# A change to a kernel

A Trainium2 kernel in raw Bass. Each change is traced through the code before it is run; then its result is given, and at the end why.

## The inputs

From the reference program:

~~~python
D_MODEL = 1024
BATCH = 1
SEQ = 256
DEPTH = 2
N_MIXERS = 2
SB_HEADS = 16
SB_HEAD_DIM = D_MODEL // SB_HEADS
SB_BLOCK = 128
RET_HEADS = 4
RET_QK_DIM = D_MODEL // RET_HEADS
RET_V_DIM = 2 * D_MODEL // RET_HEADS
RET_CHUNK = 128
ROPE_BASE = 10000.0
MLP_HIDDEN = 4 * D_MODEL
RMS_EPS = 1e-6
GN_EPS = 1e-6
N_SB_LAYERS = (DEPTH + N_MIXERS - 1) // N_MIXERS
N_RET_LAYERS = DEPTH // N_MIXERS
F32 = jnp.float32
DEPTH_2 = 1
N_META = 16
BLOCK = 128
PAD = BLOCK - N_META
EPS = 1e-6
NEG_INF = -1e30
H_A = 8
DK_A = 128
DV_A = 128
CONV_K = 4
CHUNK = 64
H_B = 8
DH_B = 128
FORGET_BIAS = 2.0
N_KEYS = 128
N_EXPERTS = N_KEYS * N_KEYS
H_P = 8
D_QP = 256
TOPK = 16
PEER_BLOCK = 256
A_QK = H_A * DK_A
A_V = H_A * DV_A
B_W = H_B * DH_B
BRANCH_W = A_V
CONV_CH = 2 * A_QK + A_V
IN_SIZES = (CONV_CH, A_V, H_A, H_A, 3 * B_W, H_B, 2 * D_MODEL)
IN_COLS = 2 * A_QK + 2 * A_V + 2 * H_A + 3 * B_W + H_B + 2 * D_MODEL
_drawn_inputs = setup_inputs
def setup_inputs(seed=0):
    out = dict(first_inputs(seed))
    for name, value in second_inputs(seed + 1).items():
        if name != "x":
            out[name + "_2"] = value
    return out
def setup_inputs(seed=0):
    import zlib
    import numpy as np
    out = dict(_drawn_inputs(seed))
    spreads = {}
    factors = {'norm_mix_2': 4.606,
     'o_norm_a_2': 8.0,
     'q_norm_b_2': 8.0,
     'k_norm_b_2': 8.0,
     'f_bias_2': 4.861,
     'norm_ffn_2': 8.0,
     'peer_wq_2': 4.04,
     'peer_sub_keys_2': 3.98,
     'expert_u_2': 4.446,
     'expert_v_2': 4.003}
    for name, (base, spread) in spreads.items():
        noise = np.random.default_rng([zlib.crc32(name.encode()), seed]).standard_normal(out[name].shape)
        drawn = base * np.exp(spread * noise) if base else spread * noise
        out[name] = jnp.asarray(drawn.astype(out[name].dtype))
    for name, factor in factors.items():
        out[name] = (out[name] * factor).astype(out[name].dtype)
    return out
~~~

## The kernel

This version passes the check below. Parts that the changes do not touch are left out, as marked.

~~~python
from contextlib import ExitStack
import numpy as np
import concourse.bass as bass
from concourse import mybir
F32 = mybir.dt.float32
F32R = mybir.dt.float32r
I32 = mybir.dt.int32
U32 = mybir.dt.uint32
ALU = mybir.AluOpType
ACT = mybir.ActivationFunctionType
AX = mybir.AxisListType.X
P = 128
D = 1024
KD = D // P
S = 256
NT = S // P
META = 16
SM = META + S
# ... lines 19 to 21 left out
H2, DH = 8, 128
# ... lines 23 to 29 left out
SLOTS = 2
PARTS = 2
# ... lines 32 to 43 left out
AT_ONCE = ("ident", "ones", "from_here", "g_mix0", "g_mix1", "g_mlp0", "g_mlp1", "g_mixer", "g_peer_cols")
# ... lines 45 to 59 left out
    at = np.cumsum([0, CONV_CH, D, H2, H2, CONV_CH, H2, 2 * D])
# ... lines 61 to 76 left out
    where, at = {}, 0
# ... lines 78 to 81 left out
def shape_constants():
# ... lines 83 to 85 left out
    c["ones"] = np.ones((P, P))
    c["from_here"] = (p >= f)
    before = (p < f)
    c["sb_keep"] = np.concatenate([before, np.ones((P, P)), before], 1)
# ... lines 90 to 128 left out
        self.sem, self.start, self.total = nc.alloc_semaphore(name), {}, 0
# ... lines 130 to 132 left out
    def at(self, stage, k):
        return self.start[stage] + k
class Steps:
    def __init__(self, nc, name):
        self.sem, self.n = nc.alloc_semaphore(name), 0
# ... lines 138 to 143 left out
        self.name, self.first, self.n = name, first, n
COLS = (("mlp_up0", 16), ("ret_qk", 8), ("mlp_up1", 16), ("conv", 12), ("branch_b", 4), ("queries", 8))
STREAM = (("sb_v", 4), ("sb_qk", 8), ("sb_out", 4), ("mlp_up0", 16), ("mlp_down0", 16), ("ret_qk", 8), ("ret_vg", 16),
          ("ret_out", 8), ("mlp_up1", 16), ("mlp_down1", 16), ("conv", 12), ("fa_qkv", 12), ("delta_z", 4),
          ("gates", 8), ("branch_a", 4), ("branch_b", 4), ("mix_out", 4), ("queries", 8))
N_BLOCKS = sum(n for _, n in STREAM)
# ... lines 150 to 157 left out
CONV_FILLS = range(0, 3)
DELTA_POINTS = ([i for i in range(26) if i not in (2, 12, 16, 18, 25)], [0, 1, 3, 4, 5, 6, 7, 8, 11, 14, 17, 20, 21, 22, 23, 24])
FILL_AT = {(g, p): len(CONV_FILLS) + sum(len(x) for x in DELTA_POINTS[:g]) + i for g in range(2) for i, p in enumerate(DELTA_POINTS[g])}
BETWEEN_FILLS = range(40, 48)
BRANCH_FILLS = range(48, 56)
PUT = ("ret_qk",)
# ... lines 164 to 182 left out
class Program:
# ... lines 184 to 196 left out
        for name, (rows, at, n) in self.where[group].items():
            self.C[name] = t[0:rows, at:at + n]
        return t
    def memory(self):
        nc = self.nc
        self.top = self.most = (nc.sbuf_base + 63) // 32 * 32
        self.C = {}
# ... lines 204 to 206 left out
        self.w_hi = [self.place(f"weights_hi{s}", [P, BLK], F32R) for s in range(SLOTS)]
        self.w_lo = [self.place(f"weights_lo{s}", [P, BLK], F32R) for s in range(SLOTS)]
# ... lines 209 to 224 left out
        self.t_now = self.place_constants("now")
# ... lines 226 to 251 left out
        self.ret_qk = self.place("ret_qk", [P, 16, S])
# ... lines 253 to 281 left out
        at = self.top
# ... lines 283 to 298 left out
        at = self.top
        self.fa_sq = self.place("fa_sq", [P, 2, H2, SM])
        after_sq, self.top = self.top, at
        self.branch = [[self.place(f"branch_{n}0", [P, KD, S], F32R) for n in ("hi", "lo")]]
        self.top = max(self.top, after_sq, after_delta)
        at = self.top
        self.branch.append([self.place(f"branch_{n}1", [P, KD, SM], F32R) for n in ("hi", "lo")])
# ... lines 306 to 327 left out
        self.index = self.place("index", [P, UNITS, TOPK], I32)
# ... lines 329 to 342 left out
    def signals(self):
# ... lines 344 to 355 left out
        self.lo_made = nc.alloc_semaphore("block_lo_made")
# ... lines 357 to 360 left out
        self.st, at = {}, 0
# ... lines 362 to 364 left out
        self.freed_v, self.freed_a = s("cols_banks_freed_by_vector"), s("cols_banks_freed_by_scalar")
        self.cols_done_v, self.cols_done_a = s("cols_made_by_vector"), s("cols_made_by_scalar")
        for name, n in COLS:
            if name != "branch_b":
                self.freed_a.plan(name, n // 2 if name in PUT else n)
            if name in PUT or name == "queries":
                self.freed_v.plan(name, n // 2 if name in PUT else n)
            if name in ("mlp_up0", "mlp_up1", "conv", "branch_b"):
# ... lines 373 to 401 left out
        self.turned, self.turned_hi, self.turned_lo = s("pieces_turned"), s("pieces_hi_made"), s("pieces_lo_made")
# ... lines 403 to 406 left out
        (self.sb_log, self.sb_kept, self.sb_capped, self.sb_out_hi) = (
            nc.alloc_semaphore("sb_" + n) for n in ("log_made", "kept", "capped", "out_hi"))
# ... lines 409 to 418 left out
        (self.small_hi_made, self.small_lo_made, self.small_done, self.lam_exp_b, self.lam_exp_a, self.lam_y, self.lam_soft,
         self.lam_cum, self.lam_eg, self.lam_tail, self.lam_ready, self.tok_turned, self.tok_ready) = (
            nc.alloc_semaphore(n) for n in (
# ... lines 422 to 445 left out
        self.branch_lo = nc.alloc_semaphore("branch_lo_made")
# ... lines 447 to 451 left out
        (self.indexed, self.neg_top, self.gate_exp, self.dots, self.gelu, self.coefs, self.diags, self.added, self.final) = (
            nc.alloc_semaphore(n) for n in ("indices", "neg_top", "gate_exp", "dots", "gelu", "coefs", "diagonals", "rows_added",
# ... lines 454 to 456 left out
    def bank(self, b, width=BANK):
        return self.psum[:, b * BANK:b * BANK + width]
    def banks(self, first, n, width=BANK):
        return self.psum[:, first * BANK:(first + n) * BANK].rearrange("p (b n) -> p b n", b=n)[:, :, 0:width]
    def sync_blocks(self):
        w, own = self.ins["weights"], N_BLOCKS - AHEAD
        for b in range(own):
# ... lines 464 to 467 left out
            if b >= SLOTS:
                self.sp.wait_ge(self.lo_made, PARTS * (b - SLOTS + 1))
# ... lines 470 to 480 left out
    def scalar_split(self, b):
        if b >= N_BLOCKS:
            return
        n = BLK // PARTS
# ... lines 485 to 488 left out
        for p in range(PARTS):
            f = slice(p * n, (p + 1) * n)
            self.act.activation(self.w_hi[b % SLOTS][:, f], raw[:, f], ACT.Copy).then_inc(self.hi_made, 1)
    def vector_split(self, b):
        if b >= N_BLOCKS:
            return
        n = BLK // PARTS
        for p in range(PARTS):
            f = slice(p * n, (p + 1) * n)
            self.dve.wait_ge(self.hi_made, PARTS * b + p + 1)
            self.dve.tensor_tensor(self.w_lo[b % SLOTS][:, f], self.landing(b)[0][:, f], self.w_hi[b % SLOTS][:, f],
                                   ALU.subtract).then_inc(self.lo_made, 1)
    def vector_split_rest(self, b):
        f = slice(BLK // PARTS, BLK)
        self.dve.wait_ge(self.hi_made, PARTS * (b + 1))
        self.dve.tensor_tensor(self.w_lo[b % SLOTS][:, f], self.landing(b)[0][:, f], self.w_hi[b % SLOTS][:, f],
                               ALU.subtract).then_inc(self.lo_made, PARTS)
    def gpsimd_split_first(self, b):
        f = slice(0, BLK // PARTS)
        self.pool.wait_ge(self.hi_made, PARTS * b + 1)
        self.pool.tensor_tensor(self.w_lo[b % SLOTS][:, f], self.landing(b)[0][:, f], self.w_hi[b % SLOTS][:, f],
                                ALU.subtract).then_inc(self.lo_by_pool, 1)
    def product(self, out, w, x, first, last):
        (wh, wl), (xh, xl) = w, x
        self.pe.matmul(out, wh, xh, start=first, stop=False)
        self.pe.matmul(out, wh, xl, start=False, stop=False)
        return self.pe.matmul(out, wl, xh, start=False, stop=last)
    def cols_freed(self, name, s):
# ... lines 517 to 523 stand in the diff
            b = st.first + s
            pe.wait_ge(self.lo_made, PARTS * (b + 1))
            if s >= 4:
# ... lines 527 to 533 stand in the diff
                        pe.wait_ge(self.turned_lo.sem, self.turned_lo.at(turned, k + 1))
                    mm = self.product(out[:, sub, :], [y[:, k, f] for y in w],
                                      (xh[:, k, 0:width], xl[:, k, 0:width]), k == 0, k == KD - 1)
            mm.then_inc(self.blocks_read, 1)
    def cols_bank(self, name, s, width):
        if width > S:
            return self.banks(2 * (s % 4), 2, width)
        return self.bank(COLS_BANKS.get(name, 0) + s % 4).rearrange("p (two n) -> p two n", two=2)
    def rows_bank(self, name, u, t):
        return self.bank(ROWS_BANKS.get(name, 4) + 2 * (u % 2) + t)
    def tensor_rows(self, name, n_k, x, turned=None, ready=None, between=None):
        pe, st, halves = self.pe, self.st[name], HALVES[name]
        per_half = n_k // ROWS_K
        for u in range(halves):
            for kb in range(per_half):
                b = st.first + u * per_half + kb
                last = u == halves - 1 and kb == per_half - 1
                if between and (u, kb) == (1, 2):
                    between()
                if last and turned:
                    pe.wait_ge(self.rows_done.sem, self.rows_done.at(name, NT * u))
                    for k in range(KD // 2):
                        for t in range(NT):
                            tr = self.turn_h(turned, k, t)
                        tr.then_inc(self.turned.sem, 1)
                pe.wait_ge(self.lo_made, PARTS * (b + 1))
                if ready and u == 0:
                    pe.wait_ge(*ready(kb))
                w = [y[b % SLOTS][:, :].rearrange("p (k n) -> p k n", k=ROWS_K) for y in (self.w_hi, self.w_lo)]
                for t in range(NT):
                    if kb == 0 and u >= 2:
                        pe.wait_ge(self.rows_done.sem, self.rows_done.at(name, NT * (u - 2) + t + 1))
                    for k in range(ROWS_K):
                        kk = kb * ROWS_K + k
                        mm = self.product(self.rows_bank(name, u, t), [y[:, kk, t * P:(t + 1) * P] for y in x],
# ... lines 569 to 603 left out
    def scalar_rows(self, name, turned=None, gain=None):
        st = self.st[name]
# ... lines 606 to 611 left out
    def vector_rows(self, name, n_k, evac, turned=None, gain=None):
        st, halves = self.st[name], HALVES[name]
# ... lines 614 to 640 left out
    def scalar_turned(self, name, gain, k0, k1):
        for k in range(k0, k1):
            self.act.wait_ge(self.turned.sem, self.turned.at(name, k + 1))
            self.act.activation(self.x[0][:, k, 0:S], self.turned_bank(name, k), ACT.Copy, scale=gain[:, k:k + 1]).then_inc(self.turned_hi.sem, 1)
    def vector_turned(self, name, gain, k0, k1):
        for k in range(k0, k1):
# ... lines 647 to 655 left out
    def scalar_put(self, name, dst, width):
        st = self.st[name]
        for s in range(st.n):
            self.act.wait_ge(self.blocks_read, st.first + s + 1)
            self.scalar_split(st.first + s + SLOTS)
            if s % 2 == 1:
                self.act.activation(dst[:, 2 * s:2 * s + 2, :], self.cols_bank(name, s, width), ACT.Copy).then_inc(self.freed_a.sem, 1)
    def vector_put(self, name, dst, width):
        st = self.st[name]
        for s in range(st.n):
            self.dve.wait_ge(self.blocks_read, st.first + s + 1)
            self.vector_split(st.first + s + SLOTS)
            if s % 2 == 0:
                self.dve.tensor_copy(dst[:, 2 * s:2 * s + 2, :], self.cols_bank(name, s, width)).then_inc(self.freed_v.sem, 1)
# ... lines 670 to 708 left out
    def tensor_stick(self):
# ... lines 710 to 717 left out
        for t in range(NT):
            mm = pe.matmul(self.bank(0)[:, t * P:(t + 1) * P], self.C["ones"][:, :], self.diag_root[t][:, :], start=True, stop=True)
# ... lines 720 to 741 left out
    def tensor_stick_block(self, i, part):
        pe, sub, key = self.pe, part % 2, part // 2
        b = self.st["sb_qk"].first + 2 * i + key
        if sub == 0:
            pe.wait_ge(self.lo_made, PARTS * (b + 1))
            if i:
                pe.wait_ge(self.sb_put_k if key else self.sb_put_q, i)
        w = [y[b % SLOTS][:, :].rearrange("p (k n) -> p k n", k=KD) for y in (self.w_hi, self.w_lo)]
        f = slice(sub * P, (sub + 1) * P)
        out = self.bank(4 + key)[:, sub * S:(sub + 1) * S]
        for k in range(KD):
            mm = self.product(out, [y[:, k, f] for y in w], [y[:, k, 0:S] for y in self.x], k == 0, k == KD - 1)
        if sub:
            mm.then_inc(self.blocks_read, 1)
    def tensor_stick_out(self, kb, part):
        pe, t, u = self.pe, part % 2, part // 2
        b = self.st["sb_out"].first + 2 * kb + u
        if t == 0:
            pe.wait_ge(self.lo_made, PARTS * (b + 1))
# ... lines 761 to 765 left out
        w = [y[b % SLOTS][:, :].rearrange("p (k n) -> p k n", k=ROWS_K) for y in (self.w_hi, self.w_lo)]
        for k in range(ROWS_K):
# ... lines 768 to 770 left out
            mm = self.product(self.rows_bank("sb_out", u, t), [y[:, kk, t * P:(t + 1) * P] for y in self.sb_o],
# ... lines 772 to 791 left out
    def tensor_stick_sums(self, c):
# ... lines 793 to 796 left out
        for j in range(2):
            L = self.bank(2 * b + j)
            pe.matmul(L[:, 0:S], self.C["from_here"][:, :], self.sb_sp[:, b, j, 0:S], start=True, stop=False)
            pe.matmul(L[:, P:S], self.C["ones"][:, :], self.sb_sp[:, b, j, S:384], start=False, stop=True)
# ... lines 801 to 957 left out
    def scalar_mlp(self, i):
        act, up = self.act, f"mlp_up{i}"
        self.scalar_squares(f"mlp{i}", self.junk_a[:, :])
        st = self.st[up]
        for s in range(st.n):
# ... lines 963 to 966 left out
            act.activation(self.mlp_relu[:, s % 2], self.cols_bank(up, s, S), ACT.Relu).then_inc(self.freed_a.sem, 1)
            act.wait_ge(self.freed_a.sem, self.freed_a.at(up, s + 1))
# ... lines 969 to 973 left out
    def vector_mlp(self, i):
        dve, up = self.dve, f"mlp_up{i}"
        self.vector_squares(f"mlp{i}", self.junk_v[:, :])
        st = self.st[up]
        for s in range(st.n):
            self.vector_split(st.first + s + SLOTS)
            dve.wait_ge(self.freed_a.sem, self.freed_a.at(up, s + 1))
            self.v_step.of(dve.tensor_tensor(self.mlp_sq[:, s % 2], self.mlp_relu[:, s % 2], self.mlp_relu[:, s % 2], ALU.mult))
            dve.wait_ge(self.v_step.sem, self.v_step.n)
            dve.wait_ge(self.cols_done_a.sem, self.cols_done_a.at(up, s + 1))
            dve.tensor_tensor(self.mlp[1][:, 2 * s:2 * s + 2, :], self.mlp_sq[:, s % 2], self.mlp[0][:, 2 * s:2 * s + 2, :],
                              ALU.subtract).then_inc(self.cols_done_v.sem, 1)
        self.vector_inverse(f"mlp{i}")
        dve.wait_ge(self.inverse_ready, i + 1)
        if i == 0:
            self.vector_rows("mlp_down0", HID // P, self.add_scaled_to_h, "ret", self.C["g_mix1"])
        else:
            self.vector_last_rows()
    def head_columns(self, hd):
        return slice(hd * RET_V, (hd + 1) * RET_V)
    def tensor_retention(self):
        pe = self.pe
        self.tensor_cols("ret_qk", self.x, S, "ret", 0, 2)
        self.tensor_diag_ready("ret")
        for t in range(NT):
            mm = pe.matmul(self.bank(4)[:, t * P:(t + 1) * P], self.C["ones"][:, :], self.diag_root[t][:, :], start=True, stop=True)
# ... lines 1000 to 1009 stand in the diff
            self.tensor_retention_rows(hd, 1)
            self.tensor_retention_values(hd)
        pe.wait_ge(self.ret_v_put, RET_H * NT)
        pe.wait_ge(self.ret_g_put, RET_H * NT)
        for kb in range(RET_H):
            for u in range(2):
                if kb == 1 and u == 0:
                    self.tensor_retention_turn(RET_H - 1)
                for t in range(NT):
                    self.tensor_retention_out(kb, u, t)
        self.tensor_turn_rest("ret_out", "mlp1")
    def tensor_retention_rows(self, hd, gate):
        pe, put = self.pe, self.ret_g_put if gate else self.ret_v_put
        for kb in range(2):
            b = self.st["ret_vg"].first + 4 * hd + 2 * gate + kb
            pe.wait_ge(self.lo_made, PARTS * (b + 1))
            w = [y[b % SLOTS][:, :].rearrange("p (k n) -> p k n", k=ROWS_K) for y in (self.w_hi, self.w_lo)]
            for t in range(NT):
                if kb == 0 and hd:
                    pe.wait_ge(put, NT * (hd - 1) + t + 1)
                for k in range(ROWS_K):
                    kk = kb * ROWS_K + k
                    mm = self.product(self.bank(4 + 2 * gate + t), [y[:, kk, t * P:(t + 1) * P] for y in self.x], [y[:, k, :] for y in w],
                                      kk == 0, kk == KD - 1)
            mm.then_inc(self.blocks_read, 1)
    def tensor_retention_scores(self, hd):
        pe, qk, b = self.pe, self.ret_qk, self.bank(hd % 2)
# ... lines 1037 to 1064 left out
    def tensor_retention_out(self, kb, u, t):
        pe = self.pe
        b = self.st["ret_out"].first + 2 * kb + u
        if t == 0:
            pe.wait_ge(self.lo_made, PARTS * (b + 1))
            pe.wait_ge(self.turned_lo.sem, self.turned_lo.at("ret_out", 2 * (kb + 1)))
        w = [y[b % SLOTS][:, :].rearrange("p (k n) -> p k n", k=ROWS_K) for y in (self.w_hi, self.w_lo)]
        for k in range(ROWS_K):
            kk = kb * ROWS_K + k
            mm = self.product(self.rows_bank("ret_out", u, t), [y[:, kk, t * P:(t + 1) * P] for y in self.ret_o], [y[:, k, :] for y in w],
# ... lines 1075 to 1081 left out
    def scalar_retention(self):
# ... lines 1083 to 1085 left out
        self.scalar_put("ret_qk", self.ret_qk, S)
        for hd in range(RET_H):
# ... lines 1088 to 1109 left out
    def vector_rotate(self, key, pair):
        dve, step, o = self.dve, self.v_step, 8 * key + 4 * pair
        for b in range(2):
            dve.wait_ge(*self.cols_freed("ret_qk", o // 2 + b))
        both = self.ret_qk[:, o:o + 4, :].rearrange("p (h two) n -> p h two n", two=2)
# ... lines 1115 to 1127 left out
    def vector_retention(self):
        dve, st, vg, out = self.dve, self.st["ret_qk"], self.st["ret_vg"].first, self.st["ret_out"].first
        self.vector_squares("ret", self.junk_v[:, :])
        self.vector_diag("ret", self.rstd)
        for s in range(st.n):
            dve.wait_ge(self.blocks_read, st.first + s + 1)
            self.vector_split(st.first + s + SLOTS)
            if s % 2 == 0:
                dve.tensor_copy(self.ret_qk[:, 2 * s:2 * s + 2, :], self.cols_bank("ret_qk", s, S)).then_inc(self.freed_v.sem, 1)
# ... lines 1137 to 1143 left out
        for hd in range(RET_H):
# ... lines 1145 to 1215 left out
        dve, st = self.dve, self.st["mlp_down1"]
# ... lines 1217 to 1250 left out
        act, st = self.act, self.st["mlp_down1"]
# ... lines 1252 to 1267 left out
        act.activation(self.small[0][:, :, :], self.C["small"].rearrange("p (k n) -> p k n", k=KD), ACT.Copy).then_inc(self.small_hi_made, 1)
        self.scalar_split(st.first + st.n - 1 + SLOTS)
    def gpsimd_between(self):
        pool = self.pool
        for name, roots, sums, made in (("mixer", self.mixer_root, self.mixer_sum, self.mixer_sums), ("final", self.rstd, self.final_sum, self.final_sums)):
            pool.wait_ge(made, 1)
            pool.tensor_tensor(roots[:, 0:NT], sums[:, 0:NT], self.power[:, :].to_broadcast([P, NT]), ALU.pow).then_inc(self.rooted.sem, NT)
    def mixer_piece(self, k):
        return self.bank(4 + k // 2)[:, k % 2 * S:(k % 2 + 1) * S]
    def piece_scaled(self, k):
        return self.junk_v[:, k % 4 * S:(k % 4 + 1) * S]
    def meta_scaled(self):
        return self.junk_v[:, 0:KD * META].rearrange("p (k n) -> p k n", k=KD)
    def tensor_mixer_pieces(self, pieces):
        for k in pieces:
            for t in range(NT):
                tr = self.pe.transpose(self.mixer_piece(k)[:, t * P:(t + 1) * P], self.hg[:, t, k * P:(k + 1) * P], self.C["ident"][:, :])
        tr.then_inc(self.turned.sem, 1)
    def tensor_mixer_first(self):
        pe = self.pe
        pe.wait_ge(self.meta_normed, 1)
        pe.wait_ge(self.gained, 2)
        for k in range(KD):
            tr = pe.transpose(self.bank(0)[:, k * META:(k + 1) * META], self.meta_rows[:, k * P:(k + 1) * P], self.C["ident"][0:META, 0:META])
        tr.then_inc(self.turned.sem, 1)
# ... lines 1293 to 1304 stand in the diff
        for k in range(KD):
            self.act.wait_ge(self.pieces_scaled, k + 2)
            self.act.activation(self.x[0][:, k, META:SM], self.piece_scaled(k), ACT.Copy).then_inc(self.turned_hi.sem, 1)
    def vector_mixer_norm(self):
        dve = self.dve
        dve.wait_ge(self.turned_hi.sem, self.turned_hi.at("mixer", 1))
        dve.tensor_tensor(self.x[1][:, :, 0:META], self.meta_scaled(), self.x[0][:, :, 0:META], ALU.subtract).then_inc(self.turned_lo.sem, 1)
        dve.wait_ge(self.small_hi_made, 1)
        dve.tensor_tensor(self.small[1][:, :, :], self.C["small"].rearrange("p (k n) -> p k n", k=KD), self.small[0][:, :, :],
                          ALU.subtract).then_inc(self.small_lo_made, 1)
        dve.wait_ge(self.turned_lo.sem, self.turned_lo.at("mixer", 1))
        dve.wait_ge(self.roots_moved.sem, self.roots_moved.at("mixer", 1))
        for k in range(KD + 1):
            if k < KD:
                if k >= 4:
                    dve.wait_ge(self.turned_lo.sem, self.turned_lo.at("mixer", k - 2))
                dve.scalar_tensor_tensor(self.piece_scaled(k), self.mixer_piece(k), self.C["g_mixer"][:, k:k + 1], self.junk_a[:, 0:S],
                                         ALU.mult, ALU.mult).then_inc(self.pieces_scaled, 1)
            if k:
                dve.wait_ge(self.turned_hi.sem, self.turned_hi.at("mixer", k + 1))
                dve.tensor_tensor(self.x[1][:, k - 1, META:SM], self.piece_scaled(k - 1), self.x[0][:, k - 1, META:SM],
                                  ALU.subtract).then_inc(self.turned_lo.sem, 1)
        self.vector_split(self.st["mlp_down1"].first + self.st["mlp_down1"].n - 1 + SLOTS)
        for t in range(NT):
            dve.wait_ge(self.rooted.sem, self.rooted.at("final", t + 1))
            dve.tensor_scalar(self.h[:, t, :], self.hg[:, t, :], self.rstd[:, t:t + 1], None, ALU.mult).then_inc(self.h_normed, 1)
    def row(self, name):
        return self.lam[0:H2, self.LAM.index(name), :]
# ... lines 1333 to 1337 left out
    def tensor_pick(self, out, name, h, quarter, width, start=True):
        at = slice(quarter * QUARTER, quarter * QUARTER + H2)
        return self.pe.matmul(out, self.C["pick"][at, h * P:(h + 1) * P], self.lam[at, self.LAM.index(name), 0:width], start=start, stop=True)
    def small_rows(self, g):
        return self.bank(6, SM)[32 * g:32 * g + H2, :]
    def tensor_small(self):
        pe = self.pe
        pe.wait_ge(self.small_lo_made, 1)
        for k in range(KD):
            mm = self.product(self.bank(6, SM)[0:SMALL_W, :], [y[:, k, :] for y in self.small], [y[:, k, :] for y in self.x],
# ... lines 1348 to 1367 left out
    def vector_lam(self, i):
        dve, C, row, step = self.dve, self.C, self.row, self.v_step
# ... lines 1370 to 1379 left out
        elif i == 1:
# ... lines 1381 to 1384 left out
            ones = C["ones"][0:H2, :]
            for j, (c, n) in enumerate(TILES):
                scan = dve.tensor_tensor_scan(row("G")[:, c:c + n], ones[:, 0:n], row("g")[:, c:c + n], 0.0, ALU.mult, ALU.add)
# ... lines 1388 to 1424 left out
    def tensor_sums(self, squares, c, width):
        for j in range(2):
            mm = self.pe.matmul(self.bank(2 * (c % 3) + j, width), self.C["ones"][:, :], squares[:, j, :], start=True, stop=True)
        mm.then_inc(self.rms_sums.sem, 1)
    def scalar_roots(self, stage, squares, c, width, scale):
        act = self.act
        act.wait_ge(self.rms_sums.sem, self.rms_sums.at(stage, c + 1))
        act.activation(squares, self.banks(2 * (c % 3), 2, width), ACT.Ln, bias=self.C["eps"][:, 0:1], scale=scale).then_inc(self.rms_read.sem, 1)
        act.wait_ge(self.rms_read.sem, self.rms_read.at(stage, c + 1))
        act.activation(squares, squares, ACT.Exp, scale=-0.5).then_inc(self.rms_ready.sem, 1)
    def tensor_conv(self):
        pe, st = self.pe, self.st["conv"]
        xh, xl = self.x
        for s in range(st.n):
            b = st.first + s
            pe.wait_ge(self.lo_made, PARTS * (b + 1))
            if s >= 3:
                pe.wait_ge(self.freed_a.sem, self.freed_a.at("conv", s - 2))
            w = [y[b % SLOTS][:, :].rearrange("p (k n) -> p k n", k=KD) for y in (self.w_hi, self.w_lo)]
            for k, sub in [(k, sub) for k in range(KD) for sub in range(2)] if s == 0 else [(k, sub) for sub in range(2) for k in range(KD)]:
                f = slice(sub * P, (sub + 1) * P)
                if s == 0 and sub == 0:
                    pe.wait_ge(self.turned_lo.sem, self.turned_lo.at("mixer", k + 2))
                mm = self.product(self.conv_bank(s)[:, sub, :], [y[:, k, f] for y in w], (xh[:, k, :], xl[:, k, :]), k == 0, k == KD - 1)
            mm.then_inc(self.blocks_read, 1)
            if s == 0:
                self.tensor_small()
            elif s == 5:
                self.tensor_token_columns()
        for c in range(8):
            pe.wait_ge(self.rms_sq.sem, self.rms_sq.at("conv", c + 1))
            if c < 3:
                pe.wait_ge(self.freed_a.sem, self.freed_a.at("conv", st.n - 2 + c))
# ... lines 1458 to 1465 stand in the diff
        w = self.C["conv"].rearrange("p (c k) -> p c k", k=CONV_K)
        behind = {4: (0, 1), 5: (2, 3), 6: (4, 5), 7: (6,), 8: (7,), 9: (8,), 10: (9,), 11: (10,)}
        act.wait_ge(self.conv_moved, 1)
        for s in range(st.n):
            act.wait_ge(self.blocks_read, st.first + s + 1)
            self.scalar_split(st.first + s + SLOTS)
            at = 2 * (s % 4)
            if s >= 4:
                act.wait_ge(self.cols_done_v.sem, self.cols_done_v.at("conv", s - 3))
            act.activation(self.conv_in[:, at:at + 2, pad:], self.conv_bank(s), ACT.Copy)
            for sub in range(2):
                j = 2 * s + sub
                moved = act.activation(self.conv_out[:, j, :], self.conv_bank(s)[:, sub, :], ACT.Copy, scale=w[:, j, pad:pad + 1])
            moved.then_inc(self.freed_a.sem, 1)
            if s < 4:
                self.scalar_lam(s)
            elif s == 5:
                self.scalar_spread()
            for old in behind.get(s, ()):
                self.scalar_conv_silu(old)
        act.preload_act_table_set(LN_EXP)
        for c in range(8):
# ... lines 1488 to 1495 stand in the diff
        act.activation(x, x, ACT.Silu).then_inc(self.conv_silu, 1)
        if s < 8:
            act.wait_ge(self.conv_silu, s + 1)
            act.activation(self.conv_squares(s), x, ACT.Square).then_inc(self.rms_sq.sem, 1)
    def vector_conv(self):
        dve, pad, st, step = self.dve, CONV_K - 1, self.st["conv"], self.v_step
        w = self.C["conv"].rearrange("p (c k) -> p c k", k=CONV_K)
        for s in range(st.n):
            self.vector_split(st.first + s + SLOTS)
            dve.wait_ge(self.freed_a.sem, self.freed_a.at("conv", s + 1))
            value = {}
            for tap in range(pad):
                for sub in range(2):
                    j = 2 * s + sub
                    x, out, wt = self.conv_in[:, 2 * (s % 4) + sub, tap:tap + SM], self.conv_out[:, j, :], w[:, j, tap:tap + 1]
                    if tap:
                        dve.wait_ge(step.sem, value[sub])
                    ins = dve.scalar_tensor_tensor(out, x, wt, out, ALU.mult, ALU.add)
                    if tap == pad - 1 and sub:
                        ins.then_inc(self.cols_done_v.sem, 1)
                    else:
                        step.of(ins)
                    value[sub] = step.n
            dve.wait_ge(step.sem, step.n)
# ... lines 1520 to 1527 left out
        for i in CONV_FILLS:
# ... lines 1529 to 1532 left out
    def each(self, constant, n, at=0):
# ... lines 1534 to 1546 left out
    def level_count(self, lvl, t):
        return sum(len(self.active(l)) for l in range(1, lvl)) + self.active(lvl).index(t) + 1
    def fill(self, i):
        name, s, sub = HALF_BLOCKS[i]
        return name, s, sub, self.st[name].first + s
    def fill_made(self, i):
        name, s, sub, b = self.fill(i)
        return (self.blocks_read, b + 1) if sub else (self.half_made, i // 2 + 1)
    def tensor_fill(self, i):
        pe = self.pe
        name, s, sub, b = self.fill(i)
        x, width = ([y[:, :, META:SM] for y in self.x], S)
        if name == "fa_qkv":
            x, width = self.x, SM
        elif name == "branch_a":
            x = self.branch[0]
        if sub == 0:
            pe.wait_ge(self.lo_made, PARTS * (b + 1))
        if i:
            pe.wait_ge(self.fill_moved, i)
        w = [y[b % SLOTS][:, :].rearrange("p (k n) -> p k n", k=KD) for y in (self.w_hi, self.w_lo)]
        f = slice(sub * P, (sub + 1) * P)
        for k in range(KD):
            mm = self.product(self.bank(FILL_BANK, width), [y[:, k, f] for y in w], [y[:, k, 0:width] for y in x], k == 0, k == KD - 1)
        mm.then_inc(self.blocks_read if sub else self.half_made, 1)
    def scalar_fill(self, i):
        act = self.act
        name, s, sub, b = self.fill(i)
        c = 2 * s + sub
        act.wait_ge(*self.fill_made(i))
        if name == "fa_qkv":
            act.activation(self.fa_qkv[:, c, :], self.bank(FILL_BANK, SM), ACT.Copy).then_inc(self.fill_moved, 1)
        elif name == "delta_z":
            act.activation(self.spent(0)[:, c // HG, c % HG, :], self.bank(FILL_BANK, S), ACT.Silu).then_inc(self.fill_moved, 1)
        else:
            act.activation(self.y[c // KD][:, c % KD, :], self.bank(FILL_BANK, S), ACT.Copy if c // KD else ACT.Sigmoid).then_inc(self.fill_moved, 1)
        if sub:
            self.scalar_split(b + SLOTS)
    def vector_fill(self, i):
        name, s, sub, b = self.fill(i)
# ... lines 1587 to 1596 left out
        pe, C, d = self.pe, self.C, self.d
# ... lines 1598 to 1756 left out
    def vector_delta(self, group):
# ... lines 1758 to 1783 left out
        for t, (c, n) in enumerate(TILES):
# ... lines 1785 to 1789 left out
            first = dve.tensor_tensor(at, kk[:, 0:HG * n].rearrange("p (h n) -> p h n", h=HG), self.d_gam[0:n, :, tile], ALU.mult)
# ... lines 1791 to 1868 left out
        i, hd = c // 4, 2 * (c % 4)
# ... lines 1870 to 1873 left out
        pe, C = self.pe, self.C
# ... lines 1875 to 1894 left out
    def scalar_outs(self):
# ... lines 1896 to 1902 left out
        for c in range(12):
            squares, width = self.out_squares(c)
            self.scalar_roots("outs", squares, c, width, 1.0 / DH)
# ... lines 1906 to 1910 left out
    def scalar_branch_hi(self, c):
        heads = slice(2 * c, 2 * c + 2)
        self.act.wait_ge(self.rms_scaled.sem, self.rms_scaled.at("outs", 8 + c + 1))
        self.act.activation(self.branch[0][0][:, heads, :], self.delta_outputs()[:, heads, :], ACT.Copy).then_inc(self.branch_hi, 1)
    def vector_branch_lo(self, c):
        heads = slice(2 * c, 2 * c + 2)
        self.dve.wait_ge(self.branch_hi, c + 1)
        self.dve.tensor_tensor(self.branch[0][1][:, heads, :], self.delta_outputs()[:, heads, :], self.branch[0][0][:, heads, :],
                               ALU.subtract).then_inc(self.branch_lo, 1)
    def vector_outs(self):
        dve, C, ws = self.dve, self.C, self.stat[:, 0:1]
# ... lines 1922 to 1940 left out
            if c == 3:
                both = out.rearrange("p (a h) n -> p a h n", a=2)
                dve.wait_ge(self.rms_sq.sem, self.rms_sq.at("outs", 2))
                dve.tensor_tensor(both, both, z, ALU.mult).then_inc(self.z_gated, 1)
                dve.wait_ge(self.z_gated, 1)
            if c > 9:
                self.vector_branch_lo(c - 10)
            if c in (3, 6, 10):
                self.vector_fill(self.OUT_FILLS[{3: 3, 6: 7, 10: 10}[c]])
        for c in range(2, 4):
            self.vector_branch_lo(c)
    def tensor_forgetting(self):
        pe, C = self.pe, self.C
        q, k = self.fa_qkv[:, 0:H2, :], self.fa_qkv[:, H2:2 * H2, :]
        for i in range(H2 + 2):
            if i < H2:
                if i == 0:
                    pe.wait_ge(self.rms_read.sem, self.rms_read.at("outs", 12))
                    pe.wait_ge(self.rms_scaled.sem, self.rms_scaled.at("outs", 8))
                if i >= 2:
                    pe.wait_ge(*self.attended("shifted", "fa", i - 1))
                for t in range(NT):
                    w = META + P * (t + 1)
                    pe.matmul(self.fa_scores(i, t), q[:, i, META + t * P:META + (t + 1) * P], k[:, i, 0:w], start=True, stop=False)
# ... lines 1965 to 1970 stand in the diff
                if h:
                    pe.wait_ge(*self.attended("outputs", "fa", h))
                for t in range(NT):
                    for j in range(t + 2):
                        n = TILES[j][1]
                        mm = pe.matmul(self.fa_values(t, 1), self.fa_v[0:n, j, h * P:(h + 1) * P], self.fa_p[0:n, 2 * t + j, :],
                                       start=(j == 0), stop=(j == t + 1))
                mm.then_inc(self.attention["values"].sem, 1)
            if i < H2:
                if i == 0:
                    pe.wait_ge(self.branch_lo, 4)
                self.tensor_fill(BRANCH_FILLS[i])
            h = i - 1
            if 0 <= h < H2:
                pe.wait_ge(*self.attended("differences", "fa", h + 1))
                if h:
                    pe.wait_ge(*self.attended("weights", "fa", h))
                for t in range(NT):
                    for j in range(t + 2):
# ... lines 1990 to 1995 stand in the diff
        return self.bank(6)[:, t * P:(t + tiles) * P]
    def scalar_forgetting(self):
        act, fs = self.act, self.fa_stat
        for i in range(H2 + 3):
            if i < H2:
                act.wait_ge(*self.attended("bounded", "fa", i + 1))
                for t in range(NT):
                    x = self.fa_x[:, i % 2, t, 0:META + P * (t + 1)]
                    e = act.activation(x, x, ACT.Exp, bias=fs[:, i, 0, t:t + 1], accum_out=fs[:, i, 1, t:t + 1])
                e.then_inc(self.attention["exp"].sem, 1)
            h = i - 3
            if h >= 0:
                act.wait_ge(*self.attended("outputs", "fa", h + 1))
                act.activation(self.branch[1][0][:, h, 0:S], self.spent(1)[:, h // HG, h % HG, :], ACT.Copy).then_inc(self.branch_hi, 1)
            h = i - 1
            if 0 <= h < H2:
                act.wait_ge(*self.attended("sums", "fa", h + 1))
                if h:
                    act.wait_ge(*self.attended("values", "fa", h))
                for t in range(NT):
                    ps = self.bank(4 + t)
                    act.activation(self.fa_p[0:META, 2 * t, :], ps[0:META, 0:P], ACT.Copy)
                    p = act.activation(self.fa_p[:, 2 * t + 1:3 * t + 2, :], ps[:, P:(t + 2) * P].rearrange("p (a b) -> p a b", b=P), ACT.Copy)
                p.then_inc(self.attention["weights"].sem, 1)
            if i < H2 and i % 2:
                self.scalar_split(self.st["branch_a"].first + i // 2 + SLOTS)
    def vector_forgetting(self):
        dve, C, step, fs = self.dve, self.C, self.v_step, self.fa_stat
        for i in range(H2 + 3):
# ... lines 2025 to 2040 left out
                dve.wait_ge(step.sem, step.n)
                for t in range(NT):
                    if t:
                        dve.wait_ge(*self.attended("shifted", "fa", i + 1))
                    m = dve.tensor_reduce(fs[:, i, 0, t:t + 1], self.fa_x[:, i % 2, t, 0:META + P * (t + 1)], AX, ALU.max, negate=True)
                m.then_inc(self.attention["bounded"].sem, 1)
            h = i - 2
            if 0 <= h < H2:
                dve.wait_ge(*self.attended("values", "fa", h + 1))
                dve.tensor_copy(self.spent(1)[:, h // HG, h % HG, :], self.fa_values(0, NT)).then_inc(self.attention["outputs"].sem, 1)
            if i < H2:
                if i % 2:
                    self.vector_fill(BRANCH_FILLS[i - 1])
                dve.wait_ge(*self.attended("exp", "fa", i + 1))
                step.of(dve.reciprocal(fs[:, i, 2, :], fs[:, i, 1, :]))
                dve.wait_ge(step.sem, step.n)
                for t in range(NT):
                    x = self.fa_x[:, i % 2, t, 0:META + P * (t + 1)]
                    r = dve.tensor_scalar(x, x, fs[:, i, 2, t:t + 1], None, ALU.mult)
                r.then_inc(self.attention["differences"].sem, 1)
            h = i - 3
            if h >= 0:
                dve.wait_ge(self.branch_hi, 4 + h + 1)
                dve.tensor_tensor(self.branch[1][1][:, h, 0:S], self.spent(1)[:, h // HG, h % HG, :], self.branch[1][0][:, h, 0:S],
# ... lines 2065 to 2072 stand in the diff
        act, st = self.act, self.st["branch_b"]
        act.activation(self.y[1][:, :, :], self.y[1][:, :, :], ACT.Sigmoid).then_inc(self.gates_b, 1)
        for s in range(st.n):
            self.scalar_split(st.first + s + SLOTS)
            act.wait_ge(self.merged, s + 1)
            if s == 0:
                act.dma_start(self.t_peer[:, :], self.ins["constants_peer"]).then_inc(self.peer_landed, 16)
            act.activation(self.branch[0][0][:, 2 * s:2 * s + 2, :], self.y[0][:, 2 * s:2 * s + 2, :], ACT.Copy).then_inc(self.merged_hi, 1)
        self.scalar_rows("mix_out", "peer", self.C["g_peer_cols"])
    def vector_merge(self):
        dve, y, step, st = self.dve, self.y, self.v_step, self.st["branch_b"]
        self.vector_split(st.first - 1 + SLOTS)
        dve.wait_ge(self.fill_moved, len(HALF_BLOCKS))
        dve.wait_ge(self.gates_b, 1)
        for s in range(st.n):
            at = slice(2 * s, 2 * s + 2)
            dve.wait_ge(self.blocks_read, st.first + s + 1)
            dve.tensor_tensor(y[1][:, at, :], self.cols_bank("branch_b", s, S), y[1][:, at, :], ALU.mult).then_inc(self.y_gated, 1)
            dve.wait_ge(self.y_gated, s + 1)
            dve.tensor_tensor(y[0][:, at, :], y[0][:, at, :], y[1][:, at, :], ALU.add).then_inc(self.merged, 1)
            self.vector_split(st.first + s + SLOTS)
            dve.wait_ge(self.merged_hi, s + 1)
            dve.tensor_tensor(self.branch[0][1][:, at, :], y[0][:, at, :], self.branch[0][0][:, at, :],
                              ALU.subtract).then_inc(self.cols_done_v.sem, 1)
        dve.wait_ge(self.h_normed, 2)
        self.vector_rows("mix_out", KD, self.add_to_h, "peer", self.C["g_peer_cols"])
    def tensor_experts(self):
        pe, st, keys = self.pe, self.st["queries"], self.C["keys"]
        def scores(s):
# ... lines 2102 to 2104 left out
            pe.wait_ge(self.freed_v.sem, self.freed_v.at("queries", s + 1))
            pe.wait_ge(self.freed_a.sem, self.freed_a.at("queries", s + 1))
# ... lines 2107 to 2115 left out
        for s in range(st.n):
            b = st.first + s
            pe.wait_ge(self.lo_made, PARTS * (b + 1))
            if s in (2, 3):
                pe.wait_ge(self.lo_by_pool, s - 1)
            if s >= 2:
                pe.wait_ge(self.freed_v.sem, self.freed_v.at("queries", s - 1))
                pe.wait_ge(self.freed_a.sem, self.freed_a.at("queries", s - 1))
            w = [y[b % SLOTS][:, :].rearrange("p (k n) -> p k n", k=KD) for y in (self.w_hi, self.w_lo)]
            for sub in range(2):
                f = slice(sub * P, (sub + 1) * P)
                for k in range(KD):
                    if s == 0 and sub == 0:
                        pe.wait_ge(self.turned_lo.sem, self.turned_lo.at("peer", k + 1))
                    mm = self.product(self.bank(4 + 2 * (s % 2) + sub, S), [y[:, k, f] for y in w],
# ... lines 2131 to 2161 left out
    def scalar_experts(self):
        act, st = self.act, self.st["queries"]
# ... lines 2164 to 2170 left out
        for s in range(st.n):
            act.wait_ge(self.blocks_read, st.first + s + 1)
            act.activation(self.queries[:, s % 2, 1, :], self.query_bank(s, 1), ACT.Copy).then_inc(self.freed_a.sem, 1)
# ... lines 2174 to 2184 left out
        for u in range(UNITS):
            for g, (k0, k1) in enumerate(GROUPS[u]):
                if (u, g) != (0, 0):
                    self.scalar_group(u, g, k0, k1)
# ... lines 2189 to 2194 left out
    def scalar_group(self, u, g, k0, k1):
        act = self.act
        act.wait_ge(self.dots, u * TOPK + k1)
        act.activation(self.coef[:, u, k0:k1], self.act_in[:, u, k0:k1], ACT.Gelu).then_inc(self.gelu, 1)
        act.wait_ge(self.coefs, sum(len(x) for x in GROUPS[:u]) + g + 1)
        for k in range(k0, k1):
            n = u * TOPK + k
            if n >= TOPK and (k % 4 == 0 or k == k0):
                act.wait_ge(self.added, n - TOPK + min(4 - k % 4, k1 - k))
            act.activation(self.diag[:, k, :], self.C["ident"][:, :], ACT.Copy, scale=self.coef[:, u, k:k + 1]).then_inc(self.diags, 1)
    def vector_experts(self):
        dve, st = self.dve, self.st["queries"]
        self.vector_squares("peer", self.tokens[:, 0, :])
        for s in range(st.n):
# ... lines 2209 to 2211 left out
            dve.tensor_copy(self.queries[:, s % 2, 0, :], self.query_bank(s, 0)).then_inc(self.freed_v.sem, 1)
            if s == 0:
                self.vector_choose(0, "halves")
            elif s == 1:
                self.vector_choose(0, "index")
# ... lines 2217 to 2227 left out
            elif s == 6:
                self.vector_choose(1, "pairs")
                self.vector_choose(1, "index")
# ... lines 2231 to 2237 left out
        for u in range(UNITS):
            for g, (k0, k1) in enumerate(GROUPS[u]):
                if u or g > 1:
                    self.vector_dots(u, k0, k1)
                if u or g:
                    self.vector_coefs(u, g, k0, k1)
# ... lines 2244 to 2257 left out
    CHOICE = ("halves", "pairs", "index")
    def vector_choose(self, u, part):
# ... lines 2260 to 2287 left out
        dve.scalar_tensor_tensor(self.index[:, u, :], self.half_index[:, 0, :], float(KEYS), self.half_index[:, 1, :], ALU.mult,
# ... lines 2289 to 2297 left out
    def vector_dots(self, u, k0, k1):
        dve, t = self.dve, u % NT
        for k in range(k0, k1):
# ... lines 2301 to 2305 left out
    def vector_coefs(self, u, g, k0, k1):
# ... lines 2307 to 2312 left out
        dve.scalar_tensor_tensor(self.coef[:, u, k0:k1], self.coef[:, u, k0:k1], self.soft[:, u, 2:3], self.gate[:, u, k0:k1],
                                 ALU.mult, ALU.mult).then_inc(self.coefs, 1)
    def gpsimd_experts(self):
# ... lines 2316 to 2320 left out
        for u in range(UNITS):
            pool.wait_ge(self.indexed, u + 1)
            for k in range(TOPK):
                n = u * TOPK + k
                if EARLY - AHEAD <= n < EARLY + SLOTS:
                    pool.wait_ge(self.lo_made, PARTS * (N_BLOCKS - AHEAD - SLOTS + n - (EARLY - AHEAD) + 1))
# ... lines 2327 to 2330 left out
                pool.indirect_dma_start(self.uv[ROW_BUFFER[n]][:, :], None, self.ins["expert_uv"],
                                        bass.IndirectOffsetOnAxis(ap=self.index[:, u, k:k + 1], axis=0)).then_inc(self.uv_in[ROW_BUFFER[n]], 16)
# ... lines 2333 to 2359 left out
    def scalar_program(self):
        act = self.act
        act.dma_start(self.t_now[:, :], self.ins["constants_now"]).then_inc(self.now_landed, 16)
# ... lines 2363 to 2445 left out
~~~

## The check

Each version is built for the chip and then run in the instruction-level simulator with its race detector on. The run must end, and the outputs must be finite and agree with the reference within bounds. A version can fail by a data race, a semaphore race, a deadlock, NaN or inf, wrong values, a read of memory that it has not written, or a refusal by the build. The simulator fills memory that was never written with NaN and refuses most reads of bytes that still belong to an earlier tile.

## Change 1, to the kernel above

~~~diff
--- before.py
+++ after.py
@@ -517,7 +517,7 @@
         if name in PUT and s % 2 == 0:
             return self.freed_v.sem, self.freed_v.at(name, s // 2 + 1)
         return self.freed_a.sem, self.freed_a.at(name, s // 2 + 1 if name in PUT else s + 1)
-    def tensor_cols(self, name, x, width, turned=None, s0=0, s1=None):
+    def tensor_cols(self, name, x, width, turned=None, s0=0, s1=None, started=False):
         pe, st = self.pe, self.st[name]
         xh, xl = x
         for s in range(s0, s1 or st.n):
@@ -527,7 +527,7 @@
                 pe.wait_ge(*self.cols_freed(name, s - 4))
             w = [y[b % SLOTS][:, :].rearrange("p (k n) -> p k n", k=KD) for y in (self.w_hi, self.w_lo)]
             out = self.cols_bank(name, s, width)
-            for sub in range(2):
+            for sub in range(int(started and s == 0), 2):
                 f = slice(sub * P, (sub + 1) * P)
                 for k in range(KD):
                     if turned and s == 0 and sub == 0:
@@ -1000,10 +1000,11 @@
         mm.then_inc(self.roots_spread.sem, 1)
         self.tensor_cols("ret_qk", self.x, S, None, 2, 8)
         pe.wait_ge(self.turns_scaled, 2)
-        pe.wait_ge(self.freed_v.sem, self.freed_v.at("ret_qk", 4))
-        pe.wait_ge(self.freed_a.sem, self.freed_a.at("ret_qk", 4))
         for hd in range(RET_H):
             self.tensor_retention_rows(hd, 0)
+            if hd == 0:
+                pe.wait_ge(self.freed_v.sem, self.freed_v.at("ret_qk", 4))
+                pe.wait_ge(self.freed_a.sem, self.freed_a.at("ret_qk", 4))
             self.tensor_retention_scores(hd)
             if hd:
                 self.tensor_retention_turn(hd - 1)
@@ -1293,12 +1294,18 @@
         self.tensor_mixer_pieces(range(KD // 2))
     def tensor_mixer_norm(self):
         pe = self.pe
+        self.tensor_idle(1, 2)
         pe.wait_ge(self.gained, 4)
         self.tensor_mixer_pieces(range(KD // 2, KD))
+        self.tensor_idle(3, 2)
         pe.wait_ge(self.diag_v.sem, self.diag_v.at("mixer", NT))
         for t in range(NT):
             mm = pe.matmul(self.bank(2)[:, t * P:(t + 1) * P], self.C["ones"][:, :], self.diag_root[t][:, :], start=True, stop=True)
         mm.then_inc(self.turned.sem, 1)
+        self.tensor_idle(3, 3)
+    def tensor_idle(self, bank, n):
+        for _ in range(n):
+            self.pe.matmul(self.bank(bank, 3 * P), self.C["ones"][:, :], self.t_now[:, 0:3 * P], start=True, stop=True)
     def scalar_mixer_norm(self):
         self.act.wait_ge(self.turned.sem, self.turned.at("mixer", 4))
         self.act.activation(self.junk_a[:, 0:S], self.bank(2, S), ACT.Copy).then_inc(self.roots_moved.sem, 1)
@@ -1458,8 +1465,8 @@
             else:
                 pe.wait_ge(self.rms_read.sem, self.rms_read.at("conv", c - 2))
             self.tensor_sums(self.conv_squares(c), c, SM)
-            if c in (2, 5, 7):
-                self.tensor_fill(CONV_FILLS[c // 3])
+            if c in (1, 5, 7):
+                self.tensor_fill(CONV_FILLS[(c + 1) // 3])
         pe.wait_ge(self.rms_read.sem, self.rms_read.at("conv", 8))
     def scalar_conv(self):
         act, pad, st = self.act, CONV_K - 1, self.st["conv"]
@@ -1488,8 +1495,8 @@
             self.scalar_roots("conv", self.conv_squares(c), c, SM, 1.0)
             if c in (2, 5):
                 self.scalar_fill(CONV_FILLS[c // 3])
+        self.scalar_fill(CONV_FILLS[2])
         self.scalar_conv_silu(st.n - 1)
-        self.scalar_fill(CONV_FILLS[2])
     def scalar_conv_silu(self, s):
         act, x = self.act, self.conv_out[:, 2 * s:2 * s + 2, :]
         act.wait_ge(self.cols_done_v.sem, self.cols_done_v.at("conv", s + 1))
@@ -1965,6 +1972,8 @@
                 for t in range(NT):
                     mm = self.tensor_pick(self.fa_scores(i, t), "ncum", i, t, META + P * (t + 1), start=False)
                 mm.then_inc(self.attention["scores"].sem, 1)
+            if i >= H2:
+                self.tensor_branch_start(3 * (i - H2), 3 * (i - H2) + 3)
             h = i - 2
             if h >= 0:
                 pe.wait_ge(*self.attended("weights", "fa", h + 1))
@@ -1990,6 +1999,15 @@
                         c, n = TILES[j]
                         tr = pe.transpose(self.bank(4 + t)[0:n, j * P:(j + 1) * P], self.fa_x[:, h % 2, t, c:c + n], C["ident"][:, :])
                 tr.then_inc(self.attention["sums"].sem, 1)
+    def tensor_branch_start(self, k0, k1):
+        pe, b = self.pe, self.st["branch_b"].first
+        w = [y[b % SLOTS][:, :].rearrange("p (k n) -> p k n", k=KD) for y in (self.w_hi, self.w_lo)]
+        if k0 == 0:
+            pe.wait_ge(self.lo_made, PARTS * (b + 1))
+        for k in range(k0, k1):
+            pe.wait_ge(self.branch_lo, 4 + k + 1)
+            self.product(self.cols_bank("branch_b", 0, S)[:, 0, :], [y[:, k, 0:P] for y in w], [y[:, k, 0:S] for y in self.branch[1]],
+                         k == 0, k == KD - 1)
     def fa_scores(self, h, t):
         return self.bank(2 * (h % 2) + t, META + P * (t + 1))
     def fa_values(self, t, tiles):
@@ -2065,8 +2083,8 @@
                                   ALU.subtract).then_inc(self.branch_lo, 1)
     def tensor_merge(self):
         pe = self.pe
-        pe.wait_ge(self.branch_lo, 4 + H2)
-        self.tensor_cols("branch_b", self.branch[1], S)
+        self.tensor_branch_start(6, KD)
+        self.tensor_cols("branch_b", self.branch[1], S, started=True)
         self.tensor_rows("mix_out", KD, self.branch[0], "peer",
                          lambda kb: (self.cols_done_v.sem, self.cols_done_v.at("branch_b", 2 * kb + 2)))
     def scalar_merge(self):
~~~

### Trace

1. The diff in order, without judgement.
 - `tensor_cols` gains `started`; with it, trip s=0 runs only sub=1.
 - `tensor_retention`: the `freed_v` and `freed_a` waits at `("ret_qk", 4)` move behind `tensor_retention_rows(0, 0)`, which writes banks 4 and 5.
 - `tensor_mixer_norm`: `tensor_idle` adds 2 matmuls to bank 1, then 2 and 3 to bank 3, 384 columns each, from `C["ones"]` and `t_now[:, 0:384]`.
 - `tensor_conv`: fills are issued at c in (1, 5, 7) with index `(c + 1) // 3`. This touches `FILL_BANK`, `half_made`, `blocks_read` and `fill_moved`.
 - `scalar_conv`: `scalar_fill(CONV_FILLS[2])` moves before the last silu.
 - `tensor_forgetting` and `tensor_merge`: `tensor_branch_start` begins branch_b block 0, sub 0, in pieces k=0..2, 3..5 and 6..7.

2. Retention. Do the rows of head 0 overwrite a bank that ret_qk still occupies? They go to `self.bank(4 + 2 * gate + t)`, banks 4 and 5. The base `COLS_BANKS` for ret_qk is left out. The diagonal sums are written to bank 4 while ret_qk trips 2..7 are still ahead, which fits a base of 0 and column banks 0..3. Bank 4's sums are guarded by `turns_scaled, 2`, which still stands before the rows. The scores, at `bank(hd % 2)`, come after both moved waits. Could the moved waits hang? The puts that feed them wait for `blocks_read` up to the last ret_qk block, all issued earlier by TensorE. The splits for vg blocks 0 and 1 come from trips s=6 and 7 of the same put loops. Nothing there waits for head 0's scores.

3. Idle matmuls, legality. The output is 384 fp32 columns, 1536 bytes, inside one 2 KiB bank, and TensorE writes only PSUM. `t_now` holds ident, ones and from_here among `AT_ONCE`, 128 columns each, so 384 columns exist. The operand `C["ones"]` is already a stationary operand in this function, and `constants_now` is loaded by one DMA over `t_now[:, :]`.

4. Idle matmuls, banks. Could VectorE or ScalarE be reading bank 1 or 3? If mlp_down1 rows lie in the default banks 4..7, banks 0..3 held mlp_up1, whose evacuation precedes the down products through the made-columns wait. If the rows lay in 0..3 instead, `gained, 2` in `tensor_mixer_first` would cover u=0 (banks 0 and 1) before the bank 1 write, and `gained, 4` covers bank 3. Meta transposes are in bank 0, the root sums in bank 2, the pieces in 4..7. Later conv writes are on TensorE too, and the Trainium skill's PSUM page says matmuls start and complete in program order. No reader meets these banks.

5. Conv fills, indices by hand. `CONV_FILLS` is 0, 1, 2. Old code: c=2 gives 2//3=0, c=5 gives 5//3=1, c=7 gives 7//3=2, so fills 0, 1, 2. New code: c=1 gives 2//3=0; c=5 gives 6//3=2; c=7 gives 8//3=2. TensorE is therefore to issue fills 0, 2, 2, and fill 1 has no issuer here.

6. Does another place issue fill 1? `FILL_AT` starts at `len(CONV_FILLS)`=3, `BETWEEN_FILLS` at 40 and `BRANCH_FILLS` at 48. The printed code leaves fill 1 to `tensor_conv` alone, and anything later in TensorE's queue would sit behind the c=5 fill anyway.

7. What does TensorE wait for at c=5? Call the first fa_qkv block F. Fill 0 at c=1 has i=0, so it skips the moved wait, waits `lo_made` at 2(F+1), and increments `half_made` to 1. Fill 2 is block F+1, sub 0: it waits `lo_made` at 2(F+2). Conv trips s=10 and 11 split conv.first+12 and +13, which are F and F+1, so that one is met. Then comes
 `if i: pe.wait_ge(self.fill_moved, i)`, with i=2.

8. Who raises `fill_moved` to 2? ScalarE's loop still uses `CONV_FILLS[c // 3]` at c in (2, 5). At c=2 it runs `scalar_fill(0)`: `fill_made(0)` is `(half_made, 1)`, met, and `fill_moved` becomes 1. At c=5 it runs `scalar_fill(1)`: sub is 1, so `fill_made(1)` is `(blocks_read, F + 1)`. After conv's last block `blocks_read` is F. Only a sub=1 fill adds to it, and that is the fill 1 which TensorE has skipped. ScalarE blocks with `fill_moved` at 1.

9. Can the unseen `vector_fill` body release this? `scalar_fill` adds one per qkv fill, and its counts are complete in themselves: fill i waits for exactly i moves. An increment by VectorE for fill 1 would also need fill 1's product, hence the same missing `blocks_read`. TensorE waits for `fill_moved >= 2`, ScalarE for `blocks_read >= F+1`, and each increment lies behind the other's wait.

10. Does TensorE certainly reach c=5? It needs `rms_sq` at conv 6, raised by silus of s=0..5 inside the conv trips, and `rms_read` at conv 3, raised by `scalar_roots` for c=2, before ScalarE's c=5 stop. Both are met, so the stop is reached on every schedule.

11. `scalar_conv` order. Fill 2 before the last silu needs TensorE's c=7 sums, which need `rms_sq` 8 from silus s<8. The last silu, s=11, adds nothing to `rms_sq`. This move alone closes.

12. Branch start. At i=8, k=0..2 wait for `branch_lo` 7, raised in VectorE's trip 5; at i=9 up to 10, raised in trip 8 from outputs 6. Neither depends on TensorE's held work. The accumulation group k=0..7 is continued over three calls with start only at k=0. The bank base for branch_b is left out. At base 0, head 6's scores were read before differences count 7, waited for at i=7. `started` then skips sub 0 only for s=0, and the shared bank's sub 1 starts after sub 0 has finished.

13. Weighing. The retention, idle and silu moves close on the printed lines; the branch start depends on an unseen bank base and lies later. The fill index is certain: fills 0, 2, 2 against evacuations 0, 1, 2. The forecast is that the run stops in the conv normalisation, with TensorE at `fill_moved >= 2` and ScalarE at the block count.

Verdict before the run: it deadlocks (chance of passing: 2 in 100).

### Result

The version deadlocked.

~~~text
DeadlockException: Deadlock detected!
simulate(): machine quiescent with 53 timeline(s) still parked — deadlock:
  core 0 I-10506: parked on SemWait { wait: SyncWait { sync_type: semaphore, id: 116, ant_name: Some("blocks_read"), wait_mode: sem_ge_imm, wait_value: Some(125), wait_reg: None }, receive_overhead_ns: 8 }
  core 0 I-12963: parked on SemWait { wait: SyncWait { sync_type: semaphore, id: 188, ant_name: Some("rms_roots"), wait_mode: sem_ge_imm, wait_value: Some(7), wait_reg: None }, receive_overhead_ns: 7 }
  core 0 I-15188: parked on SemWait { wait: SyncWait { sync_type: semaphore, id: 196, ant_name: Some("d_prod_used"), wait_mode: sem_ge_imm, wait_value: Some(3), wait_reg: None }, receive_overhead_ns: 8 }
[cut]
~~~

## Trying a fix

Steps 5 to 8 found it. Summing `STREAM` up to `conv` gives F=124, so the first line, `blocks_read` at 125, is ScalarE in `scalar_fill(1)`, awaiting the fill that `(c + 1) // 3` skips. The `rms_roots` line at 7 is likely a follower; the list is cut.

~~~diff
--- before.py
+++ after.py
@@ -1467,5 +1467,5 @@
             self.tensor_sums(self.conv_squares(c), c, SM)
             if c in (1, 5, 7):
-                self.tensor_fill(CONV_FILLS[(c + 1) // 3])
+                self.tensor_fill(CONV_FILLS[c // 3])
         pe.wait_ge(self.rms_read.sem, self.rms_read.at("conv", 8))
     def scalar_conv(self):
~~~

With `c // 3`, the trips 1, 5 and 7 issue fills 0, 1 and 2, matching ScalarE's order. Fill 1 needs one move, made at ScalarE's c=2, and raises `blocks_read` to 125; fill 2 then finds two moves. The early fill 0 stays. What remains is the code the stop hid: the branch start rests on the left-out `COLS_BANKS` entry of branch_b, and its block waits follow splits that VectorE makes by trip 7. Chance of passing: 88 in 100.

The patched version passed the check.

The run confirms that the rest of change 1 passes together with `c // 3`; the patched version was not run on a chip. The patch cures the fault, adds no wait and gives up no part of the change: fill 0 stays at c=1. The forecast's splits "by trip 7" rest on the left-out body of `vector_fill`, and its bank doubt on left-out `COLS_BANKS` entries. The run tested no other hunk alone. The message names no engine: that its first line is ScalarE's is read from the printed code, where `scalar_fill(1)` waits for `blocks_read` at 125.

## Why change 1 failed

The rule is in the code: a semaphore wait needs its increments from work that is issued and not held behind it. Here all fills use one bank, `FILL_BANK`, and fill i waits for i moves, so TensorE and ScalarE must go through `CONV_FILLS` in the same order. Before the change TensorE used `CONV_FILLS[c // 3]` at trips 2, 5 and 7, which gave 0, 1, 2; ScalarE used it at trips 2 and 5, then `CONV_FILLS[2]` after the loop, for the same sequence. A chip with these instruction streams would hang too (not run).

The trace in hindsight. Steps 5 to 8 decided it, and they hold. Step 2 rested on the left-out `COLS_BANKS`, step 4 on unseen mlp_down1 banks, step 9 on the left-out `vector_fill` body, and step 12 on branch_b's unseen bank base. The patched version keeps the moved retention waits, the idle matmuls, the earlier scalar fill and the branch start, so the check accepts them together; for a chip that settles nothing.

To carry over. When the trip numbers at which a producer issues numbered work are changed, evaluate the index expression at each new trip and compare the resulting sequence with the one the consumer on the other engine waits for.
